# A change to a kernel

A Trainium2 kernel in raw Bass. Each change is traced through the code before it is run; then its result is given, and at the end why.

## The inputs

From the reference program:

~~~python
D_MODEL = 1024
BATCH = 1
SEQ = 256
DEPTH = 1
N_DIFF_HEADS = 4
DIFF_HEAD_DIM = 64
DIFF_V_DIM = 2 * DIFF_HEAD_DIM
DIFF_WIDTH = N_DIFF_HEADS * DIFF_V_DIM
N_MLSTM_HEADS = 4
MLSTM_QK_DIM = 64
MLSTM_V_DIM = 128
MLSTM_WIDTH = N_MLSTM_HEADS * MLSTM_V_DIM
MIX_WIDTH = DIFF_WIDTH + MLSTM_WIDTH
CONV_WIDTH = 4
CHUNK = 64
Q_BLOCK = 128
D_FF = 4 * D_MODEL
ROPE_THETA = 10000.0
EPS = 1e-6
IN_SIZES = (
    N_DIFF_HEADS * 2 * DIFF_HEAD_DIM,
    N_DIFF_HEADS * 2 * DIFF_HEAD_DIM,
    DIFF_WIDTH,
    N_MLSTM_HEADS * MLSTM_QK_DIM,
    N_MLSTM_HEADS * MLSTM_QK_DIM,
    MLSTM_WIDTH,
    MLSTM_WIDTH,
    N_MLSTM_HEADS,
    N_MLSTM_HEADS,
)
IN_WIDTH = sum(IN_SIZES)
IN_OFFSETS = tuple(int(o) for o in np.cumsum(IN_SIZES)[:-1])
CONV_CH = 2 * N_MLSTM_HEADS * MLSTM_QK_DIM
DEPTH_2 = 2
N_HEADS = 16
HEAD_DIM = D_MODEL // N_HEADS
ROPE_DIM = HEAD_DIM // 4
ROPE_THETA_2 = 500000.0
ATTN_SCALE = HEAD_DIM ** -0.5
N_DIL = len(DILATED_PAIRS)
BAND_BLOCK = 128
def setup_inputs(seed=0):
    out = dict(first_inputs(seed))
    for name, value in second_inputs(seed + 1).items():
        if name != "x":
            out[name + "_2"] = value
    return out
def setup_inputs(seed=0):
    import zlib
    import numpy as np
    out = dict(_drawn_inputs(seed))
    spreads = {}
    factors = {'conv_b': 5.146,
     'b_igate': 8.0,
     'lambda_q2': 5.863,
     'lambda_k2': 8.0,
     'a_q_norm_2': 5.524,
     'a_k_norm_2': 6.022,
     'b_q_norm_2': 7.272,
     'b_k_norm_2': 7.165,
     'ffn_conv_b_2': 8.0,
     'lambda_q1': 8.0,
     'lambda_k1': 8.0}
    for name, (base, spread) in spreads.items():
        noise = np.random.default_rng([zlib.crc32(name.encode()), seed]).standard_normal(out[name].shape)
        drawn = base * np.exp(spread * noise) if base else spread * noise
        out[name] = __import__('jax').numpy.asarray(drawn.astype(out[name].dtype))
    for name, factor in factors.items():
        out[name] = (out[name] * factor).astype(out[name].dtype)
    return out
~~~

## The kernel

This version passes the check below. Parts that the changes do not touch are left out, as marked.

~~~python
from contextlib import ExitStack, contextmanager
import numpy as np
import concourse.bass as bass
import concourse.mybir as mybir
F32 = mybir.dt.float32
F32R = mybir.dt.float32r
ALU = mybir.AluOpType
ACT = mybir.ActivationFunctionType
AX = mybir.AxisListType
P = 128
S = 256
TOK = S // P
D = 1024
KT = D // P
HD = 64
# ... lines 16 to 26 left out
NG = 3
ROT = 16
# ... lines 29 to 80 left out
class Stage:
    def __init__(self, name, trips=1, uses=(), quarters=(), counts=None):
        self.name, self.trips, self.uses, self.quarters = name, trips, list(uses), list(quarters)
        self.counts = dict(counts or {})
        assert trips == 1 or len(self.quarters) % SLOTS == 0
class Plan:
# ... lines 87 to 114 left out
    def filled(self, s, name, i=0):
        bank, n = s.use[name]
        return self.at(s, ("bank", bank), n + 1, i)
    def free(self, s, name, i=0):
        bank, n = s.use[name]
        return self.at(s, ("bank", bank), n, i)
    def slot(self, s, n):
        return (s.q0 + n) % SLOTS
    def turn(self, s, n, i=0, ahead=0):
        v = (s.q0 + n + ahead) // SLOTS
# ... lines 125 to 132 stand in the diff
def row_out_quarters():
    return [None] * 3 + ["r2"] + [None] * 3 + ["r3"]
def row_out_uses():
    return [("r0", 0), ("r2", 2), ("r1", 1), ("r3", 3)]
# ... lines 137 to 139 left out
        out += [(f"s{u}", u % 2), (f"p{u}", 2 + u % 2), (f"o{u}", 4 + u % 2)]
    return out
# ... lines 142 to 149 stand in the diff
        + [None] * 3 + ["dv1"] + [None] * 3 + ["mv1"] + [None] * 3 + ["mo1"],
        counts={"gates": 5, "lnf": 2, "gate_w": 2, "rot": 4, "cv": 4, "ecv": 1, "mqk": 2, "sig": 1, "dve_step": 16})
    diff_s = Stage("diff", uses=attention_uses(8),
# ... lines 153 to 156 left out
    mls = Stage("mlstm", uses=mls_uses, counts={"wm": 4, "oms": 4, "dve_step": 17, "act_step": 1, "orstd": 1, "osq": 1})
    proj_a = []
    q_a = []
    for g in range(NG):
# ... lines 161 to 163 left out
    half_a = Stage("half_a", trips=2, uses=proj_a + attention_uses(16), quarters=q_a,
# ... lines 165 to 171 left out
    def ffn(tag):
        up = {"cv": 4, "silu": 1, "u": 1, "uhi": 1, "ulo": 1, "dve_step": 4}
        return [
            Stage(f"ffn_{tag}_head", uses=up_names("a") + up_names("b"),
                  quarters=[None] * 3 + ["a3"] + [None] * 3 + ["b3"] + [None] * 2,
                  counts={k: 2 * v for k, v in up.items()}),
            Stage(f"ffn_{tag}_loop", trips=(U2 - 3) // 2, uses=up_names("a") + up_names("b"),
                  quarters=[None] * 3 + ["a3"] + [None] * 5 + ["b3"] + [None] * 2,
                  counts={k: 2 * v for k, v in up.items()}),
            Stage(f"ffn_{tag}_tail", uses=up_names("a") + acc,
                  quarters=[None] * 3 + ["a3"] + [None] * 3 + ["acc3"], counts=up),
        ]
    mlp_up = {"u": 1, "uhi": 1, "ulo": 1}
    stages = [
        Stage("load", counts={"dve_step": 5}),
        norm_stage("norm_in1"), in1, diff_s, mls,
# ... lines 188 to 194 stand in the diff
        Stage("mlp_tail", uses=acc, quarters=[None] * 3 + ["acc3"]),
        Stage("post_mlp", counts={"msq": 4, "pms": 1, "rstd": 1, "act_step": 1, "x_new": 2}),
# ... lines 197 to 207 stand in the diff
    return ap.rearrange("p (h s d) -> p h s d", h=heads, s=halves, d=dim)
def blocks_kernel(nc, ins, out, at_const, at_col, at_row):
    plan = make_plan()
    st = plan.stage
    at, filled, free = plan.at, plan.filled, plan.free
    with ExitStack() as ctx:
# ... lines 214 to 217 left out
        ps = ctx.enter_context(nc.psum_tensor("ps", [P, 8, 512], F32))
# ... lines 219 to 224 left out
        aT_hi = sb("aT_hi", [P, KT, S], F32R)
        aT_lo = sb("aT_lo", [P, KT, S], F32R)
# ... lines 227 to 249 left out
        atok = sb("atok", [P, 2, TOK, 4])
# ... lines 251 to 273 left out
        full = [sem(f"full{b}") for b in range(8)]
        drained = [sem(f"drained{b}") for b in range(8)]
# ... lines 276 to 284 left out
        def is_full(stg, name, i=0):
            return full[stg.use[name][0]], filled(stg, name, i)
        def is_drained(stg, name, i=0):
            return drained[stg.use[name][0]], filled(stg, name, i)
        def is_free(stg, name, i=0):
            return drained[stg.use[name][0]], free(stg, name, i)
        def bank(stg, name):
            return stg.use[name][0]
# ... lines 293 to 299 left out
        def after_sum(name, last):
            return [is_drained(st[name], last[t]) for t in range(TOK)]
# ... lines 302 to 322 left out
        def _(sp):
# ... lines 324 to 329 left out
            def load_cols(stg, i, n0, w, c0):
                for q in range(4):
                    sl = slice(c0, c0 + 512) if isinstance(c0, int) else bass.ds(c0, 512)
                    slot = plan.slot(stg, n0 + q)
                    if stg.q0 + n0 + q >= SLOTS:
                        sp.wait_ge(lo_done[slot], plan.turn(stg, n0 + q, i))
# ... lines 336 to 339 left out
            def load_rows(stg, i, n0, nq, w, t0):
                for q in range(nq):
                    slot = plan.slot(stg, n0 + q)
                    if stg.q0 + n0 + q >= SLOTS:
                        sp.wait_ge(lo_done[slot], plan.turn(stg, n0 + q, i))
                    r0 = (t0 + q) * P
# ... lines 346 to 394 left out
            for b, (t, h) in enumerate(((0, 0), (0, 1), (1, 0), (1, 1))):
                sp.wait_ge(*is_drained(st["ffn_b_tail"], f"acc{2 * t + h}"))
# ... lines 397 to 436 left out
        def _(pe):
# ... lines 438 to 440 left out
                return slot
            def signal(stg, n, ins_):
# ... lines 443 to 453 stand in the diff
                            if k == 0:
                                pe.wait_ge(*is_free(stg, names[t], i))
                            ah, al = (a[:, k, t * P:(t + 1) * P] for a in (aT_hi, aT_lo))
                            pe.matmul(o, ah, wh, start=(k == 0), stop=False)
                            pe.matmul(o, ah, wl, start=False, stop=False)
                            last = pe.matmul(o, al, wh, start=False, stop=(k == KT - 1))
                            if k == KT - 1:
# ... lines 461 to 471 stand in the diff
                            o = ps[:, bank(stg, names[f]), 0:S]
                            if k == 0:
                                pe.wait_ge(*is_free(stg, names[f], i))
                            pe.matmul(o, wh, aT_hi[:, k, :], start=(k == 0), stop=False)
                            pe.matmul(o, wh, aT_lo[:, k, :], start=False, stop=False)
                            last = pe.matmul(o, wl, aT_hi[:, k, :], start=False, stop=(k == KT - 1))
                            if k == KT - 1:
                                last.then_inc(full[bank(stg, names[f])], 1)
                    if q < 3:
                        signal(stg, n0 + q, last)
            def down(stg, i, n0, tiles, first=False, final=False):
                for f in tiles:
                    slot = await_weights(stg, n0 + f, i)
                    for t in range(TOK):
                        ah, al = (u[:, f * S + t * P:f * S + (t + 1) * P] for u in (u_hi, u_lo))
                        for h in range(2):
# ... lines 488 to 494 left out
                            if e0:
                                last.then_inc(full[2 * t + h], 1)
                    if not e0:
                        signal(stg, n0 + f, last)
            def turn(stg, src, order):
# ... lines 500 to 507 stand in the diff
                            m = const("perm_in")
                            o = o.rearrange("p (r t c) -> p r t c", t=TOK, c=8)[:, :, t, :]
                        else:
# ... lines 511 to 517 stand in the diff
            def attention(stg, units, i, probs, ready=None, prefix=""):
                units = list(units)
                n = len(units)
                for u in range(n + 2):
                    if u < n:
                        un = units[u]
                        b = bank(stg, f"s{u}")
# ... lines 525 to 527 left out
                        last.then_inc(full[b], 1)
                    if 1 <= u <= n:
                        v = u - 1
                        b = bank(stg, f"p{v}")
# ... lines 532 to 535 left out
                        last.then_inc(full[b], 1)
                    if u >= 2:
# ... lines 538 to 540 left out
                        pe.wait_ge(*is_drained(stg, f"p{v}", i))
# ... lines 542 to 545 left out
                        last.then_inc(full[b], 1)
            def turn_heads(stg, names, i, n_rot):
                pe.wait_ge(s["rot"], at(stg, "rot", n_rot, i))
                for h in range(2):
                    b = bank(stg, names[h])
# ... lines 551 to 554 left out
                                                xq[:, t, (2 * h + j) * P:(2 * h + j + 1) * P], ident)
                    last.then_inc(full[b], 1)
# ... lines 557 to 564 stand in the diff
                for k in range(KT):
                    o = ps[:, 7, t * 8:(t + 1) * 8]
                    ah, al = (a[:, k, t * P:(t + 1) * P] for a in (aT_hi, aT_lo))
                    gh, gl = (g_[:, k * 8:(k + 1) * 8] for g_ in (gt_hi, gt_lo))
                    pe.matmul(o, ah, gh, start=(k == 0), stop=False)
# ... lines 570 to 583 stand in the diff
                for t in range(TOK):
# ... lines 585 to 591 stand in the diff
            turn_heads(S_, ("kt0", "kt1"), 0, 4)
            dense_rows(S_, 0, 20, ("mo0", "mo1"))
            S_ = st["diff"]
            for nm in ("qt0", "qt1", "kt0", "kt1", "dv0", "dv1"):
                pe.wait_ge(*is_drained(st["in1"], nm))
# ... lines 597 to 600 left out
            for nm in ("mv0", "mv1"):
                pe.wait_ge(*is_drained(st["in1"], nm))
            sel = const("sel", "p (h c) -> p h c", dict(h=NH1))
            for h in range(NH1 + 1):
                if h < NH1:
                    pe.wait_ge(*is_free(S_, f"m{h}"))
                    pe.matmul(ps[:, 6, 0:S], sel[0:4, h, :], gm[0:4, 6, :], start=True, stop=True).then_inc(full[6], 1)
                    r0 = (h % 2) * HD
                    pe.wait_ge(*is_free(S_, f"s{h}"))
                    kk, qq = mqkT[r0:r0 + HD, 2 + h // 2, :], mqkT[r0:r0 + HD, h // 2, :]
                    pe.matmul(ps[:, 7, 0:S], kk[:, 0:P], qq, start=True, stop=True)
                    pe.matmul(ps[:, 7, S:S + P], kk[:, P:S], qq[:, P:S], start=True, stop=True).then_inc(full[7], 1)
                if h >= 1:
                    g = h - 1
                    b = bank(S_, f"o{g}")
                    pe.wait_ge(*is_free(S_, f"o{g}"))
                    pe.wait_ge(*is_drained(S_, f"s{g}"))
                    pe.matmul(ps[:, b, 0:129], pts[:, g % 2, 0:P], vm(0)[:, g, 0:129], start=True, stop=True)
                    pe.matmul(ps[:, b, 256:385], pts[:, g % 2, P:2 * P], vm(0)[:, g, 0:129], start=True, stop=False)
                    pe.matmul(ps[:, b, 256:385], pts[:, g % 2, 2 * P:3 * P], vm(1)[:, g, 0:129],
                              start=False, stop=True).then_inc(full[b], 1)
            pe.wait_ge(s["osq"], at(st["mlstm"], "osq", 1))
# ... lines 623 to 641 stand in the diff
            S_ = st["mlp_loop"]
            with trips(pe, S_) as i:
                dense_cols(S_, i, 0, A4)
                await_hidden(S_, 0, i)
                down(S_, i, 4, range(4))
# ... lines 647 to 656 stand in the diff
                    turn_heads(S_, (f"kt{g}0", f"kt{g}1"), i, 4 * g + 4)
                g = groups - 1
                for nm in (f"v{g}0", f"v{g}1", f"kt{g}0", f"kt{g}1"):
# ... lines 660 to 669 stand in the diff
                S_ = st[f"ffn_{tag}_loop"]
                with trips(pe, S_) as i:
                    dense_cols(S_, i, 0, A4)
                    await_hidden(S_, 0, i)
                    down(S_, i, 4, range(2))
                    dense_cols(S_, i, 6, B4)
                    await_hidden(S_, 1, i)
                    down(S_, i, 10, range(2))
                S_ = st[f"ffn_{tag}_tail"]
                dense_cols(S_, 0, 0, A4)
                await_hidden(S_, 0, 0)
                down(S_, 0, 4, range(2))
# ... lines 682 to 692 stand in the diff
            turn(st["turn_a"], o_sb, "out")
# ... lines 694 to 704 stand in the diff
            turn(st["turn_b"], o_sb, None)
            project_out("out_b", "turn_b")
            ffn("b")
        @block.scalar
        def _(act):
            chain = Chain(act, "act_step")
            LN_EXP = "natural_log_exp_and_others"
            def split(stg, n, i=0):
# ... lines 713 to 717 left out
                act.activation(w_hi[:, slot, :], w_in[:, slot, :], ACT.Copy).then_inc(hi_done[slot], 1)
            def splits(stg, ns, i=0):
                for n in ns:
                    split(stg, n, i)
            def rsqrt(dst, src, tmp, key):
                chain.link(act.activation(tmp, src, ACT.Ln, bias=EPS))
                act.activation(dst, tmp, ACT.Exp, scale=-0.5).then_inc(s[key], 1)
            def turned(stg, gain):
# ... lines 726 to 732 stand in the diff
                act.activation(hid[:].rearrange("p a b -> p (a b)"), x[:, 0, :], ACT.Square, scale=D ** -0.5,
                               accum_out=stat("ms", 2)[:, 0:1]).then_inc(s["ms"], 1)
# ... lines 735 to 738 left out
                act.activation(xn[:, 1, :], x[:, 1, :], ACT.Copy, scale=stat("rstd", 2)[:, 1:2]).then_inc(s["xn"], 1)
                chain.leave()
                turned(stg, gain)
            def post_norm(name, out_stage, names):
                stg = st[name]
                chain.enter(stg, 0)
                for n, nm in enumerate(names):
                    act.wait_ge(*is_full(out_stage, nm))
# ... lines 747 to 753 left out
            def attention(stg, units, i, outs_raw=False):
                units = list(units)
                n = len(units)
                for u in range(n + 1 + (outs_raw and 1)):
                    if u < n:
                        un = units[u]
                        act.wait_ge(*is_drained(stg, f"s{u}", i))
                        if u >= 2 and not outs_raw:
                            act.wait_ge(*is_full(stg, f"p{u - 2}", i))
# ... lines 763 to 770 left out
                    if 1 <= u <= n:
                        v = u - 1
                        act.wait_ge(*is_full(stg, f"p{v}", i))
                        if v >= 2:
                            act.wait_ge(*is_full(stg, f"o{v - 2}", i))
                        W = units[v]["tiles"] * P
                        b = bank(stg, f"p{v}")
                        act.activation(pts[:, v % 2, 0:W], ps[:, b, 0:W], ACT.Copy).then_inc(drained[b], 1)
                    if outs_raw and u >= 2:
# ... lines 780 to 782 left out
                        act.wait_ge(*is_full(stg, f"o{v}", i))
                        o = o_sb[:, un["tok"], un["head"] * P:(un["head"] + 1) * P]
                        act.activation(o, ps[:, b, 0:P], ACT.Copy).then_inc(drained[b], 1)
            def evac_v(stg, name, i, dst, src=None):
                act.wait_ge(*is_full(stg, name, i))
                b = bank(stg, name)
                src = ps[:, b, :] if src is None else src
                act.activation(dst, src, ACT.Copy).then_inc(drained[b], 1)
            def evac_q(stg, name, i, j0, scale):
                act.wait_ge(*is_full(stg, name, i))
# ... lines 793 to 798 left out
                last.then_inc(drained[b], 1)
            def evac_k(stg, name, i, j0, scale):
                act.wait_ge(*is_full(stg, name, i))
                b = bank(stg, name)
                act.activation(kT[:, j0:j0 + 2, :], ps[:, b, :].rearrange("p (j s) -> p j s", j=2), ACT.Copy,
                               scale=scale).then_inc(drained[b], 1)
            act.preload_act_table_set(LN_EXP)
            S_ = st["norm_in1"]
            act.wait_ge(s["const_in"], 48)
            norm(S_, col("g_mix"), [(s["x_in"], 16)] * TOK)
            for slot in range(SLOTS):
                act.wait_ge(loaded[slot], 16)
                act.activation(w_hi[:, slot, :], w_in[:, slot, :], ACT.Copy).then_inc(hi_done[slot], 1)
                if slot == 0:
                    act.wait_ge(s["gate_in"], 16)
                    act.activation(gt_hi[:], gt_in[:], ACT.Copy).then_inc(s["gate_w"], 1)
            act.wait_ge(s["lam"], 1)
            act.activation(stat("elam", 2), stat("dots", 2), ACT.Exp).then_inc(s["lam"], 1)
            S_ = st["in1"]
            chain.enter(S_, 0)
            splits(S_, range(0, 4))
            act.wait_ge(s["gates"], at(S_, "gates", 2))
            act.activation(gm[0:4, 2, :], gm[0:4, 1, :], ACT.Exp).then_inc(s["lnf"], 1)
            act.wait_ge(s["lnf"], at(S_, "lnf", 1))
            act.activation(gm[0:4, 3, :], gm[0:4, 2, :], ACT.Ln, bias=1.0).then_inc(s["lnf"], 1)
            splits(S_, range(4, 8))
            act.wait_ge(*is_full(S_, "gate_m"))
            act.activation(atok[:, 0, :, :], ps[:, 7, 0:8].rearrange("p (t h) -> p t h", t=2), ACT.Copy)
            act.activation(atok[:, 1, :, :], ps[:, 7, 8:16].rearrange("p (t h) -> p t h", t=2), ACT.Exp,
                           scale=-1.0).then_inc(drained[7], 1)
            splits(S_, range(8, 12))
            for f in range(4):
                act.wait_ge(*is_full(S_, f"mqk{f}"))
                act.activation(hid[:, f, :], ps[:, 4 + f, 0:S], ACT.Identity, scale=col("cw1", f * 4 + 3),
                               bias=col("cb1", f)).then_inc(s["cv"], 1)
            splits(S_, range(12, 16))
            for t in range(TOK):
                evac_v(S_, f"dv{t}", 0, vv[:, t, 0:512])
            for f in range(4):
                act.wait_ge(*is_drained(S_, f"mqk{f}"))
            act.activation(u32[:], hid[:].rearrange("p a b -> p (a b)"), ACT.Exp, scale=-1.0).then_inc(s["ecv"], 1)
            act.wait_ge(s["const_ready"], 2)
            for j in range(2):
# ... lines 842 to 848 left out
            for t in range(TOK):
                act.wait_ge(*is_full(S_, f"mo{t}"))
                act.activation(sqb[:, t, :], ps[:, 4 + t, :], ACT.Exp, scale=-1.0).then_inc(drained[4 + t], 1)
# ... lines 852 to 858 left out
            act.wait_ge(*is_drained(st["in1"], "gate_m"))
            for h in range(NH1):
                act.wait_ge(*is_drained(S_, f"m{h}"))
# ... lines 862 to 872 left out
            def relu_rows(stg, i, names, first):
                for f in range(4):
                    act.wait_ge(*is_full(stg, names[f], i))
                    act.activation(hid[:, f, :], ps[:, 4 + f, 0:S], ACT.Relu).then_inc(drained[4 + f], 1)
            def hidden_hi(stg, i, n, W=4 * S):
                act.wait_ge(s["u"], at(stg, "u", n, i))
                act.activation(u_hi[:, 0:W], u32[:, 0:W], ACT.Copy).then_inc(s["uhi"], 1)
            A4, B4 = [f"a{f}" for f in range(4)], [f"b{f}" for f in range(4)]
# ... lines 881 to 896 left out
            def project_heads(S_, i, groups, layer):
                n = [0]
                def head_norms(names):
                    for t in range(TOK):
                        act.wait_ge(*is_full(S_, names[t], i))
                        if n[0] >= 2:
                            act.wait_ge(s["ms8"], at(S_, "ms8", n[0] - 1, i))
                        act.activation(sqb[:, t, :], ps[:, bank(S_, names[t]), :], ACT.Square,
                                       scale=HD ** -0.5).then_inc(s["sq"], 1)
                        n[0] += 1
                        act.wait_ge(s["ms8"], at(S_, "ms8", n[0], i))
                        rsqrt(stat(f"rs8{t}", 8), stat(f"ms8{t}", 8), stat(f"ln8{t}", 8), "rs8")
                for g in range(groups):
                    q0 = g * 12
                    splits(S_, range(q0, q0 + 4), i)
                    head_norms((f"q{g}0", f"q{g}1"))
                    splits(S_, range(q0 + 4, q0 + 8), i)
                    for j in range(2):
                        evac_q(S_, f"qt{g}{j}", i, g * 4 + 2 * j, gq[:, 2 * (layer * 3 + g):2 * (layer * 3 + g) + 1])
                    head_norms((f"k{g}0", f"k{g}1"))
                    splits(S_, range(q0 + 8, q0 + 12), i)
                    for t in range(TOK):
                        evac_v(S_, f"v{g}{t}", i, vv[:, t, g * 512:(g + 1) * 512])
                    for j in range(2):
                        evac_k(S_, f"kt{g}{j}", i, g * 4 + 2 * j, gq[:, 2 * (layer * 3 + g) + 1:2 * (layer * 3 + g) + 2])
            def ffn(tag, layer):
                W = 2 * S
                cw = col(f"cw2{tag}").rearrange("p (j c) -> p j c", c=16)
                def convolve(stg, i, names, j, n):
                    for f in range(4):
                        act.wait_ge(*is_full(stg, names[f], i))
                        sc = cw[:, bass.ds(j, 1), 4 * f + 2:4 * f + 3].rearrange("p a b -> p (a b)")
                        bi = cw[:, bass.ds(j, 1), 4 * f + 3:4 * f + 4].rearrange("p a b -> p (a b)")
                        act.activation(hid[:, f, :], ps[:, 4 + f, 0:S], ACT.Identity, scale=sc, bias=bi).then_inc(s["cv"], 1)
                    for f in range(2):
                        act.wait_ge(*is_drained(stg, names[f], i))
# ... lines 933 to 990 left out
        def _(dve):
            chain = Chain(dve, "dve_step")
            link = chain.link
            def split(stg, n, i=0):
# ... lines 995 to 998 left out
                dve.tensor_tensor(w_lo[:, slot, :], w_in[:, slot, :], w_hi[:, slot, :].bitcast(F32),
                                  ALU.subtract).then_inc(lo_done[slot], 1)
            def splits(stg, ns, i=0):
                for n in ns:
                    split(stg, n, i)
            def turned(stg, gain):
# ... lines 1005 to 1013 stand in the diff
                                         op0=ALU.mult, op1=ALU.add,
# ... lines 1015 to 1018 left out
                turned(stg, gain)
            def post_norm(name, gain):
# ... lines 1021 to 1026 left out
                for b in range(4):
                    t, h = divmod(b, 2)
                    sl = slice(h * 512, (h + 1) * 512)
                    dve.scalar_tensor_tensor(out=xn[:, t, sl], in0=ps[:, b, :], scalar=stat("prstd", 2)[:, t:t + 1],
                                             in1=row(gain)[:, sl], op0=ALU.mult, op1=ALU.mult).then_inc(drained[b], 1)
                for t in range(TOK):
                    for h in range(2):
                        b = 2 * t + h
                        sl = slice(h * 512, (h + 1) * 512)
                        if h == 0:
                            dve.wait_ge(drained[b + 1], at(stg, ("bank", b + 1), 0))
# ... lines 1038 to 1040 left out
            def add_rows(stg, names):
                for b in range(4):
                    t, h = divmod(b, 2)
                    dve.wait_ge(*is_full(stg, names[b]))
                    sl = slice(h * 512, (h + 1) * 512)
                    dve.tensor_tensor(x[:, t, sl], ps[:, b, :], x[:, t, sl], ALU.add).then_inc(drained[b], 1)
            def attention(stg, units, i, lag_out=2):
# ... lines 1048 to 1050 left out
                for u in range(n + 2):
                    if u < n:
                        un = units[u]
                        dve.wait_ge(*is_full(stg, f"s{u}", i))
# ... lines 1055 to 1062 left out
                        last.then_inc(drained[b], 1)
                    if 1 <= u <= n:
# ... lines 1065 to 1067 left out
                        if v >= 2 and not diff:
                            dve.wait_ge(*is_drained(stg, f"o{v - 2}", i))
                        link(dve.reciprocal(stat(f"rden{v % 2}", 2)[:, 0:nseg], stat(f"den{v % 2}", 2)[:, 0:nseg]))
                        if diff:
# ... lines 1072 to 1074 left out
                            if v >= 2:
                                dve.wait_ge(*is_full(stg, f"p{v - 2}", i))
# ... lines 1077 to 1081 left out
                    if u >= 2 and not diff:
                        v = u - 2
                        un = units[v]
                        dve.wait_ge(*is_full(stg, f"o{v}", i))
# ... lines 1086 to 1091 left out
                        last.then_inc(drained[b], 1)
# ... lines 1093 to 1096 left out
            def sum_square(stg, units, v):
                un = units[v]
                dve.wait_ge(*is_drained(stg, f"o{v}"))
# ... lines 1100 to 1112 left out
            dve.tensor_tensor(gt_lo[:], gt_in[:], gt_hi[:].bitcast(F32), ALU.subtract).then_inc(s["gate_w"], 1)
            for slot in range(SLOTS):
                dve.wait_ge(hi_done[slot], 1)
                dve.tensor_tensor(w_lo[:, slot, :], w_in[:, slot, :], w_hi[:, slot, :].bitcast(F32),
                                  ALU.subtract).then_inc(lo_done[slot], 1)
            lam = row("lambda").rearrange("p (v d) -> p v d", v=4)
            for j in range(2):
                last = dve.tensor_tensor_reduce(out=rt[:, j, 0:HD], in0=lam[:, 2 * j, :], in1=lam[:, 2 * j + 1, :],
                                                scale=1.0, scalar=0.0, op0=ALU.mult, op1=ALU.add,
# ... lines 1122 to 1146 left out
            def rotate_full(names, t):
                dve.wait_ge(*is_full(S_, names[t]))
                b = bank(S_, names[t])
                v = rope_view(ps[:, b, :], 8, 2, 32)
                a = rope_view(xq[:, t, :], 8, 2, 32)
                w = rope_view(sqb[:, t, :], 8, 2, 32)
                rp = const("rope1", "p (c t d) -> p c t d", dict(c=2, t=TOK))
                cos, sin = (rp[:, c, t, :].unsqueeze(1) for c in range(2))
                dve.tensor_tensor(xq[:, t, :].rearrange("p (h d) -> p h d", d=32),
                                  ps[:, b, :].rearrange("p (h d) -> p h d", d=32),
                                  cos.broadcast_to([P, 16, 32]), ALU.mult)
                dve.tensor_tensor(w[:, :, 0, :], v[:, :, 1, :], sin.broadcast_to([P, 8, 32]), ALU.mult)
                dve.tensor_tensor(w[:, :, 1, :], v[:, :, 0, :], sin.broadcast_to([P, 8, 32]), ALU.mult)\
                    .then_inc(drained[b], 1)
                dve.wait_ge(drained[b], filled(S_, names[t]))
                dve.tensor_tensor(a[:, :, 0, :], a[:, :, 0, :], w[:, :, 0, :], ALU.subtract)
                dve.tensor_tensor(a[:, :, 1, :], a[:, :, 1, :], w[:, :, 1, :], ALU.add).then_inc(s["rot"], 1)
            splits(S_, range(0, 4))
            dve.wait_ge(*is_full(S_, "gate"))
            dve.tensor_copy(gtok[:], ps[:, 7, 0:16].rearrange("p (t g) -> p t g", t=2)).then_inc(drained[7], 1)
            for t in range(TOK):
                rotate_full(("dq0", "dq1"), t)
            dve.wait_ge(*is_full(S_, "gate_t"))
            link(dve.tensor_scalar(gi[:], ps[0:4, 7, 0:S], col("b_i", 0)[0:4, :], None, ALU.add))
            dve.tensor_scalar(gm[0:4, 7, :], ps[0:4, 7, S:2 * S], col("b_f", 0)[0:4, :], None, ALU.add)\
                .then_inc(drained[7], 1)
            dve.wait_ge(*is_drained(S_, "gate_t"))
            dve.tensor_scalar(gm[0:4, 0, :], gm[0:4, 7, :], 0.0, None, ALU.min).then_inc(s["gates"], 1)
            link(dve.tensor_scalar(gm[0:4, 6, :], gm[0:4, 7, :], 0.0, None, ALU.max))
            dve.tensor_tensor(gm[0:4, 1, :], gm[0:4, 0, :], gm[0:4, 6, :], ALU.subtract).then_inc(s["gates"], 1)
            splits(S_, range(4, 8))
            dve.wait_ge(s["lnf"], at(S_, "lnf", 2))
            link(dve.tensor_tensor(gm[0:4, 3, :], gm[0:4, 0, :], gm[0:4, 3, :], ALU.subtract))
            dve.tensor_tensor_scan(gm[0:4, 4, :], gm[0:4, 3, :], gm[0:4, 3, :], 0.0, ALU.add, ALU.bypass)\
                .then_inc(s["gates"], 1)
            dve.wait_ge(s["gates"], at(S_, "gates", 3))
            link(dve.tensor_tensor(gm[0:4, 5, :], gi[:], gm[0:4, 4, :], ALU.subtract))
            dve.tensor_tensor_scan(gm[0:4, 6, :], gm[0:4, 5, :], gm[0:4, 5, :], 0.0, ALU.max, ALU.bypass)\
                .then_inc(s["gates"], 1)
            dve.wait_ge(s["gates"], at(S_, "gates", 4))
            dve.tensor_tensor(gm[0:4, 7, :], gm[0:4, 4, :], gm[0:4, 6, :], ALU.add).then_inc(s["gates"], 1)
            splits(S_, range(8, 12))
            for f in range(4):
                dve.wait_ge(s["cv"], at(S_, "cv", f + 1))
                for back in (1, 2, 3):
                    ins_ = dve.scalar_tensor_tensor(out=hid[:, f, back:S], in0=ps[:, 4 + f, 0:S - back],
                                                    scalar=col("cw1", f * 4 + 3 - back), in1=hid[:, f, back:S],
# ... lines 1194 to 1196 left out
                    else:
                        ins_.then_inc(drained[4 + f], 1)
            dve.wait_ge(drained[7], filled(S_, "mqk3"))
            splits(S_, range(12, 16))
            dve.wait_ge(*is_full(S_, "qt0"))
            dve.wait_ge(*is_full(S_, "qt1"))
            for t in range(TOK):
                rotate_full(("dk0", "dk1"), t)
# ... lines 1205 to 1213 left out
            for t in range(TOK):
                dve.wait_ge(*is_drained(S_, f"mo{t}"))
# ... lines 1216 to 1226 left out
            def mlstm_head(g):
                b = bank(S_, f"o{g}")
                dve.wait_ge(*is_full(S_, f"o{g}"))
# ... lines 1230 to 1240 left out
                last.then_inc(drained[b], 1)
                dve.wait_ge(*is_drained(S_, f"o{g}"))
# ... lines 1243 to 1248 left out
            for h in range(NH1):
                dve.wait_ge(*is_full(S_, f"m{h}"))
                dve.tensor_tensor(sm[:, h % 2, 0:S], ps[:, 6, 0:S], ct, ALU.add)
                dve.tensor_tensor(sm[:, h % 2, S:S + P], ps[:, 6, P:S], ct[:, 0:P], ALU.add).then_inc(drained[6], 1)
                if h >= 1:
                    mlstm_head(h - 1)
                dve.wait_ge(*is_full(S_, f"s{h}"))
                dve.wait_ge(s["wm"], at(S_, "wm", h + 1))
                dve.tensor_tensor(pts[:, h % 2, 0:S + P], ps[:, 7, 0:S + P], prob[:, h % 2, 0:S + P], ALU.mult)\
                    .then_inc(drained[7], 1)
# ... lines 1259 to 1273 left out
            def square(stg, i, n, before):
                for f in range(4):
                    dve.wait_ge(*is_drained(stg, before[f], i))
# ... lines 1277 to 1285 left out
            A4, B4 = [f"a{f}" for f in range(4)], [f"b{f}" for f in range(4)]
# ... lines 1287 to 1302 left out
            def project_heads(S_, i, groups, layer):
                n = [0]
                def head_norms(names, which, j):
                    for t in range(TOK):
                        dve.wait_ge(s["sq"], at(S_, "sq", n[0] + 1, i))
                        dve.tensor_reduce(stat(f"ms8{t}", 8), sqb[:, t, :].rearrange("p (h d) -> p h d", d=HD),
                                          AX.X, ALU.add).then_inc(s["ms8"], 1)
                        n[0] += 1
                        dve.wait_ge(s["rs8"], at(S_, "rs8", n[0], i))
                        b = bank(S_, names[t])
                        xv = xq[:, t, :].rearrange("p (h d) -> p h d", d=HD)
                        dve.tensor_tensor(xv, ps[:, b, :].rearrange("p (h d) -> p h d", d=HD),
                                          stat(f"rs8{t}", 8).unsqueeze(2).broadcast_to([P, 8, HD]),
                                          ALU.mult).then_inc(drained[b], 1)
                        dve.wait_ge(*is_drained(S_, names[t], i))
                        T = tabs[:, j, t, :, :]
                        r1, r2 = (rt[:, c, :].rearrange("p (h d) -> p h d", d=ROT) for c in range(2))
                        dve.tensor_tensor(r1, xv[:, :, 0:ROT], T[:, 0, :].unsqueeze(1).broadcast_to([P, 8, ROT]), ALU.mult)
                        link(dve.tensor_tensor(r2, xv[:, :, 0:ROT], T[:, 1, :].unsqueeze(1).broadcast_to([P, 8, ROT]), ALU.mult))
                        dve.tensor_tensor(xv[:, :, 0:8], r1[:, :, 0:8], r2[:, :, 8:16], ALU.add)
                        dve.tensor_tensor(xv[:, :, 8:16], r1[:, :, 8:16], r2[:, :, 0:8], ALU.add)\
                            .then_inc(s["rot"], 1)
                for g in range(groups):
                    q0 = g * 12
                    splits(S_, range(q0, q0 + 4), i)
                    if g > 0:
                        for j in range(2):
                            dve.wait_ge(*is_full(S_, f"kt{g - 1}{j}", i))
                    head_norms((f"q{g}0", f"q{g}1"), 0, (layer * 3 + g) * 2)
                    splits(S_, range(q0 + 4, q0 + 8), i)
                    for j in range(2):
                        dve.wait_ge(*is_full(S_, f"qt{g}{j}", i))
                    head_norms((f"k{g}0", f"k{g}1"), 1, (layer * 3 + g) * 2 + 1)
                    splits(S_, range(q0 + 8, q0 + 12), i)
            def ffn(tag):
# ... lines 1338 to 1468 left out
~~~

## The check

Each version is built for the chip and then run in the instruction-level simulator with its race detector on. The run must end, and the outputs must be finite and agree with the reference within bounds. A version can fail by a data race, a semaphore race, a deadlock, NaN or inf, wrong values, a read of memory that it has not written, or a refusal by the build. The simulator fills memory that was never written with NaN and refuses most reads of bytes that still belong to an earlier tile. The race detector takes semaphore waits and drains, with what follows from them, as order. Queue order serves between TensorE's matmuls and transposes, except in the row-tile case below; on another engine it does not order a compute instruction's write after an earlier compute instruction's read, whatever the distance. It also counts as data races, when nothing orders them, two engines on one PSUM bank and 32-partition quadrant, reads included; two matmuls from different row tiles of one tiling mode into one bank and quadrant; and two Pool instructions in which different Q7 cores both read or both write the same 16 partitions, the cores being counted from each operand's start partition. A wait on an engine's compute instruction covers its earlier compute instructions. Most reads of SBUF or PSUM bytes last written under another tensor's name are refused, padding included.

## Change 1, to the kernel above

~~~diff
--- before.py
+++ after.py
@@ -125,8 +125,8 @@
         return v if s.trips == 1 else i * (len(s.quarters) // SLOTS) + v
 def up_names(tag):
     return [(f"{tag}{f}", 4 + f) for f in range(4)]
-def norm_stage(name, **more):
-    return Stage(name, uses=[(f"t{k}", k) for k in range(8)],
+def norm_stage(name, first_bank=0, **more):
+    return Stage(name, uses=[(f"t{k}", (first_bank + k) % 8) for k in range(8)],
                  counts={"hiT": 8, "ms": 2, "rstd": 1, "xn": 2, "act_step": 1, **more})
 def turn_stage(name, **more):
     return Stage(name, uses=[(f"t{k}", k) for k in range(8)], counts={"hiT": 8, **more})
@@ -142,8 +142,8 @@
 def make_plan():
     in1 = Stage(
         "in1",
-        uses=[("gate", 7), ("dq0", 0), ("dq1", 1), ("gate_t", 7), ("dk0", 2), ("dk1", 3)]
-        + [("mqk0", 4), ("mqk1", 5), ("mqk2", 6), ("gate_m", 7), ("mqk3", 7)]
+        uses=[("dq0", 0), ("dq1", 1), ("gate", 7), ("dk0", 2), ("dk1", 3), ("gate_t", 7)]
+        + [("mqk0", 4), ("mqk1", 5), ("mqk2", 6), ("mqk3", 7), ("gate_m", 7)]
         + [("dv0", 0), ("dv1", 1), ("qt0", 6), ("qt1", 7), ("mv0", 2), ("mv1", 3)]
         + [("kt0", 6), ("kt1", 7), ("mo0", 4), ("mo1", 5)],
         quarters=[None] * 3 + ["dq1"] + [None] * 3 + ["dk1"] + [None] * 3 + ["mqk3"]
@@ -188,7 +188,7 @@
         turn_stage("turn_mix"),
         Stage("out1", uses=row_out_uses(), quarters=row_out_quarters()),
         Stage("post_mix", counts={"msq": 4, "pms": 1, "rstd": 1, "act_step": 1, "x_new": 2}),
-        norm_stage("norm_mlp"),
+        norm_stage("norm_mlp", 4),
         Stage("mlp_head", uses=up_names("a") + up_names("b"),
               quarters=[None] * 3 + ["a3"] + [None] * 3 + ["b3"] + [None] * 4, counts={k: 2 * v for k, v in mlp_up.items()}),
         Stage("mlp_loop", trips=U1 - 2, uses=up_names("a"), quarters=[None] * 3 + ["a3"] + [None] * 4, counts=mlp_up),
@@ -197,11 +197,11 @@
         norm_stage("norm_a"), half_a,
         turn_stage("turn_a"),
         Stage("out_a", uses=row_out_uses(), quarters=row_out_quarters()),
-        norm_stage("norm_ffn_a"), *ffn("a"),
+        norm_stage("norm_ffn_a", 4), *ffn("a"),
         norm_stage("norm_b"), half_b,
         turn_stage("turn_b"),
         Stage("out_b", uses=row_out_uses(), quarters=row_out_quarters()),
-        norm_stage("norm_ffn_b"), *ffn("b"),
+        norm_stage("norm_ffn_b", 4), *ffn("b"),
     ]
     return Plan(stages)
 def rope_view(ap, heads, halves, dim):
@@ -443,11 +443,13 @@
                 by = stg.released[n]
                 if not isinstance(by, str):
                     ins_.then_inc(used[by[0][1]], 1)
-            def dense_rows(stg, i, n0, names):
+            def dense_rows(stg, i, n0, names, turned=None):
                 for q in range(4):
                     slot = await_weights(stg, n0 + q, i)
                     for kk in range(2):
                         k = 2 * q + kk
+                        if turned:
+                            pe.wait_ge(*is_drained(st[turned], f"t{k}"))
                         wh, wl = (w[:, slot, kk * 512:(kk + 1) * 512] for w in (w_hi, w_lo))
                         for t in range(TOK):
                             o = ps[:, bank(stg, names[t]), :]
@@ -461,11 +463,13 @@
                                 last.then_inc(full[bank(stg, names[t])], 1)
                     if q < 3:
                         signal(stg, n0 + q, last)
-            def dense_cols(stg, i, n0, names):
+            def dense_cols(stg, i, n0, names, turned=None):
                 for q in range(4):
                     slot = await_weights(stg, n0 + q, i)
                     for kk in range(2):
                         k = 2 * q + kk
+                        if turned:
+                            pe.wait_ge(*is_drained(st[turned], f"t{k}"))
                         for f in range(4):
                             c0 = kk * 512 + f * P
                             wh, wl = (w[:, slot, c0:c0 + P] for w in (w_hi, w_lo))
@@ -500,8 +504,9 @@
                 for k in range(KT):
                     if stg is not st["norm_in1"]:
                         pe.wait_ge(*is_free(stg, f"t{k}"))
+                    b = bank(stg, f"t{k}")
                     for t in range(TOK):
-                        o = ps[:, k, 0:S]
+                        o = ps[:, b, 0:S]
                         if order is None:
                             m, o = ident, o[:, t * P:(t + 1) * P]
                         elif order == "in":
@@ -511,7 +516,7 @@
                             m = const("perm_out")
                             o = o.rearrange("p (r t c) -> p r t c", t=TOK, c=2)[:, :, t, :]
                         last = pe.transpose(o, src[:, t, k * P:(k + 1) * P], m)
-                    last.then_inc(full[k], 1)
+                    last.then_inc(full[b], 1)
             def norm(stg, order=None):
                 pe.wait_ge(s["xn"], at(stg, "xn", 2))
                 turn(stg, xn, order)
@@ -557,8 +562,7 @@
             pe.wait_ge(s["const_in"], 48)
             norm(st["norm_in1"])
             S_ = st["in1"]
-            for k in range(KT):
-                pe.wait_ge(*is_drained(st["norm_in1"], f"t{k}"))
+            dense_rows(S_, 0, 0, ("dq0", "dq1"), "norm_in1")
             pe.wait_ge(s["gate_w"], at(S_, "gate_w", 2))
             pe.wait_ge(*is_free(S_, "gate"))
             for t in range(TOK):
@@ -570,14 +574,14 @@
                     pe.matmul(o, ah, gl, start=False, stop=False)
                     last = pe.matmul(o, al, gh, start=False, stop=(k == KT - 1))
             last.then_inc(full[7], 1)
-            dense_rows(S_, 0, 0, ("dq0", "dq1"))
+            dense_rows(S_, 0, 4, ("dk0", "dk1"))
             pe.wait_ge(*is_drained(S_, "gate"))
             for gi in range(2):
                 for t in range(TOK):
                     last = pe.transpose(ps[0:4, 7, gi * S + t * P:gi * S + (t + 1) * P],
                                         gtok[:, t, 4 * gi:4 * gi + 4], ident)
             last.then_inc(full[7], 1)
-            dense_rows(S_, 0, 4, ("dk0", "dk1"))
+            dense_cols(S_, 0, 8, ("mqk0", "mqk1", "mqk2", "mqk3"))
             pe.wait_ge(s["gates"], at(S_, "gates", 5))
             pe.wait_ge(*is_free(S_, "gate_m"))
             for j, r in enumerate((5, 7)):
@@ -585,7 +589,6 @@
                     last = pe.transpose(ps[:, 7, (j * 2 + t) * 4:(j * 2 + t) * 4 + 4],
                                         gm[0:4, r, t * P:(t + 1) * P], ident[0:4, 0:4])
             last.then_inc(full[7], 1)
-            dense_cols(S_, 0, 8, ("mqk0", "mqk1", "mqk2", "mqk3"))
             dense_rows(S_, 0, 12, ("dv0", "dv1"))
             turn_heads(S_, ("qt0", "qt1"), 0, 2)
             dense_rows(S_, 0, 16, ("mv0", "mv1"))
@@ -623,19 +626,15 @@
             turn(st["turn_mix"], o_sb, None)
             def project_out(name, turned):
                 stg = st[name]
-                for k in range(KT):
-                    pe.wait_ge(*is_drained(st[turned], f"t{k}"))
-                dense_rows(stg, 0, 0, ("r0", "r2"))
+                dense_rows(stg, 0, 0, ("r0", "r2"), turned)
                 dense_rows(stg, 0, 4, ("r1", "r3"))
             project_out("out1", "turn_mix")
             norm(st["norm_mlp"])
-            for k in range(KT):
-                pe.wait_ge(*is_drained(st["norm_mlp"], f"t{k}"))
             def await_hidden(stg, n, i):
                 pe.wait_ge(s["ulo"], at(stg, "ulo", n, i))
             A4, B4 = [f"a{f}" for f in range(4)], [f"b{f}" for f in range(4)]
             S_ = st["mlp_head"]
-            dense_cols(S_, 0, 0, A4)
+            dense_cols(S_, 0, 0, A4, "norm_mlp")
             dense_cols(S_, 0, 4, B4)
             await_hidden(S_, 1, 0)
             down(S_, 0, 8, range(4), first=True)
@@ -647,10 +646,10 @@
             S_ = st["mlp_tail"]
             await_hidden(S_, 0, 0)
             down(S_, 0, 0, range(4), final=True)
-            def project_heads(S_, i, groups):
+            def project_heads(S_, i, groups, turned):
                 for g in range(groups):
                     n = g * 12
-                    dense_rows(S_, i, n, (f"q{g}0", f"q{g}1"))
+                    dense_rows(S_, i, n, (f"q{g}0", f"q{g}1"), turned if g == 0 else None)
                     dense_rows(S_, i, n + 4, (f"k{g}0", f"k{g}1"))
                     turn_heads(S_, (f"qt{g}0", f"qt{g}1"), i, 4 * g + 2)
                     dense_rows(S_, i, n + 8, (f"v{g}0", f"v{g}1"))
@@ -660,10 +659,8 @@
                     pe.wait_ge(*is_drained(S_, nm, i))
             def ffn(tag):
                 norm(st[f"norm_ffn_{tag}"])
-                for k in range(KT):
-                    pe.wait_ge(*is_drained(st[f"norm_ffn_{tag}"], f"t{k}"))
                 S_ = st[f"ffn_{tag}_head"]
-                dense_cols(S_, 0, 0, A4)
+                dense_cols(S_, 0, 0, A4, f"norm_ffn_{tag}")
                 dense_cols(S_, 0, 4, B4)
                 await_hidden(S_, 1, 0)
                 down(S_, 0, 8, range(2), first=True)
@@ -682,11 +679,9 @@
                 await_hidden(S_, 1, 0)
                 down(S_, 0, 6, range(2), final=True)
             norm(st["norm_a"], "in")
-            for k in range(KT):
-                pe.wait_ge(*is_drained(st["norm_a"], f"t{k}"))
             S_ = st["half_a"]
             with trips(pe, S_) as i:
-                project_heads(S_, i, NG)
+                project_heads(S_, i, NG, "norm_a")
                 attention(S_, units_a(), i, prob, "prob")
             for b in (4, 5):
                 pe.wait_ge(drained[b], at(st["turn_a"], ("bank", b), 0))
@@ -694,11 +689,9 @@
             project_out("out_a", "turn_a")
             ffn("a")
             norm(st["norm_b"])
-            for k in range(KT):
-                pe.wait_ge(*is_drained(st["norm_b"], f"t{k}"))
             S_ = st["half_b"]
             with trips(pe, S_) as i:
-                project_heads(S_, i, 1)
+                project_heads(S_, i, 1, "norm_b")
                 attention(S_, units_b(), i, prob, "prob")
             for b in (4, 5):
                 pe.wait_ge(drained[b], at(st["turn_b"], ("bank", b), 0))
@@ -726,7 +719,7 @@
                 for k in range(KT):
                     act.wait_ge(*is_full(stg, f"t{k}"))
                     g = 1.0 if gain is None else gain[:, k:k + 1]
-                    act.activation(aT_hi[:, k, :], ps[:, k, 0:S], ACT.Copy, scale=g).then_inc(s["hiT"], 1)
+                    act.activation(aT_hi[:, k, :], ps[:, bank(stg, f"t{k}"), 0:S], ACT.Copy, scale=g).then_inc(s["hiT"], 1)
             def norm(stg, gain, x_ready):
                 chain.enter(stg, 0)
                 act.wait_ge(*x_ready[0])
@@ -1005,9 +998,10 @@
                 for k in range(KT):
                     dve.wait_ge(s["hiT"], at(stg, "hiT", k + 1))
                     g = 1.0 if gain is None else gain[:, k:k + 1]
-                    dve.scalar_tensor_tensor(out=aT_lo[:, k, :], in0=ps[:, k, 0:S], scalar=g,
+                    b = bank(stg, f"t{k}")
+                    dve.scalar_tensor_tensor(out=aT_lo[:, k, :], in0=ps[:, b, 0:S], scalar=g,
                                              in1=aT_hi[:, k, :].bitcast(F32), op0=ALU.mult,
-                                             op1=ALU.subtract).then_inc(drained[k], 1)
+                                             op1=ALU.subtract).then_inc(drained[b], 1)
             def norm(stg, gain, x_ready):
                 dve.wait_ge(*x_ready[1])
                 dve.tensor_tensor_reduce(out=u32[:], in0=x[:, 1, :], in1=x[:, 1, :], scale=1.0 / D, scalar=0.0,
~~~

### Trace

1. The diff, hunk by hunk.
 - `norm_stage` gains `first_bank`: tile t{k} goes to bank `(first_bank + k) % 8`.
 - `in1` uses are reordered: on bank 7, from gate, gate_t, gate_m, mqk3 to gate, gate_t, mqk3, gate_m.
 - `norm_mlp`, `norm_ffn_a` and `norm_ffn_b` start at bank 4.
 - `dense_rows` and `dense_cols` gain `turned`, a wait for the drained t{k} ahead of each k.
 - `turn` writes bank `b` and increments `full[b]`.
 - PE `in1`: the eight-tile wait goes; dq moves ahead of gate, dk ahead of gate_t, mqk (quarters 8 to 11) ahead of gate_m.
 - `project_out`, the mlp head, `project_heads` and `ffn` swap the eight-tile wait for the `turned` argument.
 - ScalarE and VectorE `turned` read bank `b`; VectorE increments `drained[b]`. No other ScalarE or VectorE line changes.

2. Bank rotation. With `first_bank` 4, t0..t3 sit in banks 4..7 and t4..t7 in banks 0..3. PE writes `ps[:, b, ...]` and signals `full[b]`; ScalarE waits `is_full(stg, f"t{k}")` and reads `ps[:, bank(stg, f"t{k}"), 0:S]`; VectorE reads `ps[:, b, 0:S]` and increments `drained[b]`. All four take the bank from the same `use` entry. The two turn stages and the norms with the default still get b = k. Could t4 in bank 0 overwrite rows that post_norm still reads? `is_free(stg, "t4")` waits on `drained[0]` up to the earlier use, which VectorE increments from its reading instruction in `post_norm`. That closes it.

3. Per-tile waits. In dq, k=0 waits for t0 drained. VectorE writes `aT_lo[:, 0, :]` in the instruction carrying that increment, after waiting for `hiT` 1, so both halves of aT are ready. Output bank 0 also has `is_free(dq0)`, and bank 1 has `is_free(dq1)`, which needs t1 drained before the t=1 product at k=0. The middle trip k=4 waits for t4 and the last, k=7, for t7. ScalarE and VectorE may still be reading banks 2..7 while PE writes 0 and 1, but those are different banks. The gate products then read every k of aT; dq has waited for all eight. No race here.

4. The same waits inside loops. `half_a` calls `project_heads(S_, i, NG, "norm_a")` inside `trips`. `is_drained(st[turned], f"t{k}")` has i=0 and belongs to a one-trip stage, so it is a fixed level that later trips meet at once; no semaphore reset appears in the printed lines. Groups 1 and 2 pass None, after group 0 has waited for all k. For `mlp_head` and the ffn heads, A4 waits for all eight tiles before `down` can touch banks 0..3.

5. `in1` by values on bank 7. Take counts relative to t7 as 1. The new list gives gate 2, gate_t 3, mqk3 4, gate_m 5. Since `filled` uses n+1 and `free` uses n, gate_m waits in PE for `drained[7]` >= 4, and ScalarE's `is_full(S_, "gate_m")` becomes `full[7]` >= 5. The PE order is dq, gate, dk, gate_t, mqk, gate_m, matching the list order, so counts and increments agree in number.

6. Does the first half of `in1` progress? VectorE's `splits(S_, range(0, 4))` precedes its wait for gate. The initial loops over SLOTS already split the first quarters, and the quarter list names dq1 as the release of quarter 3, so `splits(n)` appears to fill the quarter after the one released; its body is left out. PE now issues dq first, so these can proceed. Then gate is filled (2) and copied to `gtok` (drained 2), dk runs, gate_t is filled (3), and VectorE drains it (3) and raises `gates` to 2. ScalarE, waiting for `gates` 2, does Exp and Ln, giving `lnf` 2. Both engines run `splits(4, 8)`, and VectorE continues to `gates` 5. No cycle yet.

7. Now mqk. PE needs quarters 8..11. If `splits(4, 8)` supplies them, as step 6 reads it, PE proceeds: mqk0..2 into banks 4..6 and mqk3 into bank 7 under `is_free(mqk3)`, `drained[7]` >= 3, which holds. `full[7]` becomes 4. If instead `splits(8, 12)` supplied them, PE would stop even sooner, since ScalarE's `splits(S_, range(8, 12))` stands after its gate_m wait.

8. Then gate_m. PE: `pe.wait_ge(s["gates"], at(S_, "gates", 5))` is met; next, `pe.wait_ge(*is_free(S_, "gate_m"))` wants `drained[7]` >= 4, the draining of mqk3. Who makes the fourth increment? VectorE's mqk loop, `ins_.then_inc(drained[4 + f], 1)` at f=3, each f opening with `dve.wait_ge(s["cv"], at(S_, "cv", f + 1))`. That needs cv 4.

9. Who makes cv? ScalarE: `act.activation(hid[:, f, :], ps[:, 4 + f, 0:S], ACT.Identity, ...).then_inc(s["cv"], 1)`. Its queue order is `splits(S_, range(4, 8))`, `act.wait_ge(*is_full(S_, "gate_m"))`, two `atok` activations, `splits(S_, range(8, 12))`, and only then the cv loop. It is blocked at `full[7]` >= 5. PE makes that fifth increment with the gate_m transposes, behind the wait of step 8.
 The ring is PE waits for VectorE (drained 4), VectorE for ScalarE (cv 4), ScalarE for PE (full 5). VectorE's own `splits(8, 12)` may stop it even earlier, since it follows ScalarE's split of those quarters.

10. Could anything else raise `full[7]` to 5 or `drained[7]` to 4? On bank 7, PE increments come only from t7, gate, gate_t, mqk3 and gate_m up to here; qt1 is behind gate_m in PE's queue. The `drained[7]` increment after `atok` is ScalarE's and sits behind its own blocked wait. In the old order gate_m needed only gate_t drained and was full before mqk3 was computed, so ScalarE's order fitted; now it does not.

11. Could a race be met before the stop? Up to mqk each bank-7 use is gated by the previous drain: gate by t7, gate_t by `is_drained(gate)`, mqk3 by `is_free`. Banks 2 and 3 for dk and 4 to 6 for mqk pass `is_free` against t2..t6. `gm` rows are read by PE only in gate_m, never reached. ScalarE's bank-7 reads are never reached either. No earlier fault is found.

12. Weighing. The rotation and per-tile waits hold. The swap of mqk and gate_m on PE and in the uses list, with ScalarE still taking gate_m before mqk, closes a three-engine wait cycle that occurs on every schedule, in the first projection stage. The forecast is a deadlock in `in1`, with PE at `is_free(gate_m)` and ScalarE at `is_full(gate_m)`.

Verdict before the run: it deadlocks (chance of passing: 2 in 100).

### Result

The version deadlocked.

~~~text
DeadlockException: Deadlock detected!
simulate(): machine quiescent with 27 timeline(s) still parked — deadlock:
  core 0 I-1208: parked on SemWait { wait: SyncWait { sync_type: semaphore, id: 115, ant_name: Some("drained7"), wait_mode: sem_ge_imm, wait_value: Some(4), wait_reg: None }, receive_overhead_ns: 29 }
  core 0 I-5376: parked on SemWait { wait: SyncWait { sync_type: semaphore, id: 107, ant_name: Some("full7"), wait_mode: sem_ge_imm, wait_value: Some(5), wait_reg: None }, receive_overhead_ns: 8 }
  core 0 I-7409: parked on SemWait { wait: SyncWait { sync_type: semaphore, id: 120, ant_name: Some("hi_done0"), wait_mode: sem_ge_imm, wait_value: Some(4), wait_reg: None }, receive_overhead_ns: 7 }
[cut]
~~~

## Trying a fix

Steps 8 and 9 found it: drained7 at 4 is PE's wait for gate_m, full7 at 5 ScalarE's, hi_done0 at 4 VectorE's `splits(S_, range(8, 12))`. The rest is cut. Moving ScalarE's gate_m block behind its cv loop keeps the change's PE order.

~~~diff
--- before.py
+++ after.py
@@ -816,8 +816,4 @@
             act.activation(gm[0:4, 3, :], gm[0:4, 2, :], ACT.Ln, bias=1.0).then_inc(s["lnf"], 1)
             splits(S_, range(4, 8))
-            act.wait_ge(*is_full(S_, "gate_m"))
-            act.activation(atok[:, 0, :, :], ps[:, 7, 0:8].rearrange("p (t h) -> p t h", t=2), ACT.Copy)
-            act.activation(atok[:, 1, :, :], ps[:, 7, 8:16].rearrange("p (t h) -> p t h", t=2), ACT.Exp,
-                           scale=-1.0).then_inc(drained[7], 1)
             splits(S_, range(8, 12))
             for f in range(4):
@@ -825,4 +821,8 @@
                 act.activation(hid[:, f, :], ps[:, 4 + f, 0:S], ACT.Identity, scale=col("cw1", f * 4 + 3),
                                bias=col("cb1", f)).then_inc(s["cv"], 1)
+            act.wait_ge(*is_full(S_, "gate_m"))
+            act.activation(atok[:, 0, :, :], ps[:, 7, 0:8].rearrange("p (t h) -> p t h", t=2), ACT.Copy)
+            act.activation(atok[:, 1, :, :], ps[:, 7, 8:16].rearrange("p (t h) -> p t h", t=2), ACT.Exp,
+                           scale=-1.0).then_inc(drained[7], 1)
             splits(S_, range(12, 16))
             for t in range(TOK):
~~~

ScalarE now raises cv to 4 before it waits for gate_m. VectorE can then drain mqk3 (drained7 = 4), PE fills gate_m (full7 = 5), and ScalarE drains it (5), which qt1 needs. The increments keep the order of the uses list, so no count moves. The risk is a second fault behind the first: no later stage with rotated banks has run yet, and some helper bodies are left out. The printed waits there appear to hold. Chance of passing: 88 in 100.

The patched version passed the check.

The pass confirms the cure: ScalarE no longer holds `cv` behind gate_m, while PE's new order and the uses list stay. It was not run on a chip. Only the early place of the `atok` reads is given up, and no order is added beyond need. Two readings rest on left-out lines: that `hi_done0` is VectorE's `splits(S_, range(8, 12))`, and that `qt1` waits for drained7 at 5.

## Why change 1 failed

The rule comes from the code: engines that each work through their queue in order can close a cycle of waits, so uses of one bank must be taken in compatible orders by PE, ScalarE and VectorE.

In the kernel before the change, gate_m stood before mqk3 in the uses and in PE's queue. It waited for gate_t's drain and `gates` 5, neither of which needs `cv`.

A chip would hang too: the same semaphores never reach the awaited values, and the Trainium skill, in "Debugging Trainium Hangs", names unsatisfiable waits as a cause of hangs (not run).

The trace in hindsight. Steps 8 to 10 decided it, on the values of step 5. Four statements are false.

Step 2: "The two turn stages". The plan has three: `turn_mix`, `turn_a` and `turn_b`. All three keep b = k, so the step's conclusion stands.

Step 10: "gate_m needed only gate_t drained". PE also had `pe.wait_ge(s["gates"], at(S_, "gates", 5))` in front of it.

Step 11: "ScalarE's bank-7 reads are never reached either". ScalarE reads t7 from bank 7 in `turned` during norm_in1; it is the gate_m reads and the later ones, mqk3 among them, that are not reached.

Step 11 also says that "`gm` rows are read by PE only in gate_m". PE also reads `gm[0:4, 6, :]` in the mlstm stage, though the deadlock comes before that.

Steps 6 and 7 guessed from left-out split code which splits feed mqk. PE parked at gate_m shows that mqk was issued, so the splits up to `splits(S_, range(4, 8))` were enough. The patched version leaves the rotation and the per-tile waits as they were, and its pass supports steps 2 to 4.

To carry over. When two uses of one PSUM bank swap places in one engine's queue and in the plan, compare the order in which every other engine waits for and drains those uses, and follow each new free wait back to the instruction that meets it.
